# A change to a kernel

A Trainium2 kernel in Tile. Each change is traced through the code before it is run; then its result is given, and at the end why.

## The inputs

From the reference program:

~~~python
D_MODEL = 2048
BATCH = 1
SEQ = 256
DEPTH = 2
HEAD_DIM = 128
MIX_WIDTH = D_MODEL
N_HEADS_DIFF = MIX_WIDTH // 2 // HEAD_DIM
DIFF_QK_DIM = HEAD_DIM // 2
N_HEADS_SWA = MIX_WIDTH // 2 // HEAD_DIM
N_KV_SWA = N_HEADS_SWA // 4
WINDOW = 128
BLOCK = 128
D_FF = 4 * D_MODEL
ROPE_THETA = 10000.0
EPS = 1e-6
N_MOD = 6
DIFF_W = N_HEADS_DIFF * HEAD_DIM
SWA_Q_W = N_HEADS_SWA * HEAD_DIM
SWA_KV_W = N_KV_SWA * HEAD_DIM
IN_WIDTH = 3 * DIFF_W + SWA_Q_W + 2 * SWA_KV_W
kernel_name = "hymba_style_diffattn_swa_encoder"
_drawn_inputs = setup_inputs
def setup_inputs(seed: int = 0) -> dict:
    key = jax.random.key(seed)
    ks = jax.random.split(key, 16)
    nrm = jax.random.normal
    x = nrm(ks[0], (BATCH, SEQ, D_MODEL), jnp.float32)
    c = nrm(ks[1], (BATCH, D_MODEL), jnp.float32)
    offsets = jax.random.randint(ks[2], (BATCH, 1), 0, SEQ, dtype=jnp.int32)
    positions = (offsets + jnp.arange(SEQ, dtype=jnp.int32)[None, :]).astype(jnp.int32)
    ada_w = nrm(ks[3], (DEPTH, D_MODEL, N_MOD * D_MODEL), jnp.float32) * (0.5 * D_MODEL ** -0.5)
    ada_b = nrm(ks[4], (DEPTH, N_MOD * D_MODEL), jnp.float32) * 0.1
    norm_mix = 1.0 + 0.05 * nrm(ks[5], (DEPTH, D_MODEL), jnp.float32)
    w_in = nrm(ks[6], (DEPTH, D_MODEL, IN_WIDTH), jnp.float32) * (D_MODEL ** -0.5)
    diff_lambda = nrm(ks[7], (DEPTH, 4, DIFF_QK_DIM), jnp.float32) * 0.1
    diff_subln = 1.0 + 0.05 * nrm(ks[8], (DEPTH, HEAD_DIM), jnp.float32)
    swa_sink = nrm(ks[9], (DEPTH, N_HEADS_SWA), jnp.float32)
    w_out = nrm(ks[10], (DEPTH, MIX_WIDTH, D_MODEL), jnp.float32) * (MIX_WIDTH ** -0.5)
    norm_mlp = 1.0 + 0.05 * nrm(ks[11], (DEPTH, D_MODEL), jnp.float32)
    w_up = nrm(ks[12], (DEPTH, D_MODEL, D_FF), jnp.float32) * (D_MODEL ** -0.5)
    w_down = nrm(ks[13], (DEPTH, D_FF, D_MODEL), jnp.float32) * (D_FF ** -0.5)
    final_norm = 1.0 + 0.05 * nrm(ks[14], (D_MODEL,), jnp.float32)
    return {"x": x, "c": c, "positions": positions, "ada_w": ada_w, "ada_b": ada_b,
            "norm_mix": norm_mix, "w_in": w_in, "diff_lambda": diff_lambda,
            "diff_subln": diff_subln, "swa_sink": swa_sink, "w_out": w_out,
            "norm_mlp": norm_mlp, "w_up": w_up, "w_down": w_down, "final_norm": final_norm}
def setup_inputs(seed=0):
    import zlib
    import numpy as np
    out = dict(_drawn_inputs(seed))
    spreads = {}
    factors = {'norm_mix': 5.131, 'diff_subln': 4.892, 'swa_sink': 8.0}
    for name, (base, spread) in spreads.items():
        noise = np.random.default_rng([zlib.crc32(name.encode()), seed]).standard_normal(out[name].shape)
        drawn = base * np.exp(spread * noise) if base else spread * noise
        out[name] = __import__('jax').numpy.asarray(drawn.astype(out[name].dtype))
    for name, factor in factors.items():
        out[name] = (out[name] * factor).astype(out[name].dtype)
    return out
~~~

## The kernel

This version passes the check below.

~~~python
import math
from collections import deque
from contextlib import ExitStack
import numpy as np
import concourse.bass as bass
import concourse.tile as tile
from concourse import mybir
from concourse._compat import with_exitstack
F32 = mybir.dt.float32
F32R = mybir.dt.float32r
BF16 = mybir.dt.bfloat16
I32 = mybir.dt.int32
AF = mybir.ActivationFunctionType
ALU = mybir.AluOpType
AX = mybir.AxisListType.X
PSUM = bass.MemoryType.PSUM
P = 128
S = 256
D = 2048
DEPTH = 2
NCH = D // P
FF = 4 * D
EPS = 1e-6
QA, KA, VA, QB, KB, VB = 0, 1024, 2048, 3072, 4096, 4352
HEADS = 8
DQK = 64
SLICES = {(0, 0): (256, 512, 512, 512, 256), (0, 3): (512,) * 4, (1, 0): (512,) * 4, (1, 3): (512,) * 4}
RAW = 1024
TAIL = 2
GIN = [2, 4, 4, 6]
GUP = [8, 8]
RAWB, WB = 6, 7
R0, R1, R2, R3 = (1.0, 1.0, 1.0), (0.55, 0.55, 0.65, 0.65), (0.75, 0.75, 0.75), (0.6, 0.6, 0.6, 0.6)
RATES = [dict(zip(("win", "qb", "wout"), R0)), R1, dict(zip(("win", "qb", "wout"), R2)), R3]
NEG = -1.0e30
_TWO_PI = 2.0 * math.pi
def _cw_parts():
    parts, rest = [], _TWO_PI
    for bits in (8, 8, 8):
        e = math.floor(math.log2(rest))
        q = 2.0 ** (e - bits + 1)
        p = math.floor(rest / q) * q
        parts.append(p)
        rest -= p
    parts.append(float(np.float32(rest)))
    return parts
def shape_constants():
    cst = np.zeros((P, 3 * P + 16), np.float32)
    i = np.arange(P)
    cst[:, :P] = np.eye(P, dtype=np.float32)
    q, k = i[:, None], i[None, :]
    cst[:, P : 2 * P] = np.where(k <= q, 0.0, NEG)
    cst[:, 2 * P : 3 * P] = np.where(k >= q, 0.0, NEG)
    inv_a = (10000.0 ** (-np.arange(0, 64, 2) / 64)).astype(np.float32)
    inv_b = (10000.0 ** (-np.arange(0, 128, 2) / 128)).astype(np.float32)
    cst[:, 3 * P + 0] = inv_a[i % 32]
    cst[:, 3 * P + 1] = inv_b[i % 64]
    cst[:, 3 * P + 2] = np.where(i % 64 < 32, -1.0, 1.0)
    cst[:, 3 * P + 3] = np.where(i < 64, -1.0, 1.0)
    return cst
@with_exitstack
def encoder_trunk(
    ctx: ExitStack,
    tc: tile.TileContext,
    x, c, positions, ada_w, ada_b, norm_mix, w_in, diff_lambda, diff_subln,
    swa_sink, w_out, norm_mlp, w_up, w_down, final_norm, consts, out,
):
    nc = tc.nc
    def pool(name, bufs=1, **kw):
        return ctx.enter_context(tc.tile_pool(name=name, bufs=bufs, **kw))
    cp = pool("cp")
    bp = pool("bp", 48)
    rawp = pool("rawp", RAWB)
    wp = pool("wp", WB)
    adp = pool("adp", 1)
    tp = pool("tp", 6)
    ep = pool("ep", 4)
    wtp = pool("wtp", 3)
    sp = pool("sp", 4)
    accp = pool("accp", 4, space=PSUM)
    msp = pool("msp", 2, space=PSUM)
    lgp = pool("lgp", 2, space=PSUM)
    uid = [0]
    def nm(s):
        uid[0] += 1
        return f"{s}_{uid[0]}"
    def tmp(shape=(P, 2, S), dt=F32):
        return tp.tile(list(shape), dt, tag="tmp", name=nm("tmp"))
    def bslot(dt=F32R):
        return bp.tile([P, 2, S], dt, tag="b", name=nm("b"))
    def acc_bank():
        return accp.tile([P, 2, S], F32, tag="acc", name=nm("acc"))
    def misc_bank():
        return msp.tile([P, 2, S], F32, tag="misc", name=nm("misc"))
    def small(n, tag):
        return sp.tile([P, n], F32, tag=tag, name=nm(tag))
    def const_tile(shape, name, dt=F32):
        return cp.tile(list(shape), dt, tag=name, name=name)
    def bc(ap):
        return ap.unsqueeze(1).broadcast_to([P, 2, S])
    NV = 2 * NCH + DEPTH
    def staged(n, dt=F32):
        return bslot(dt).rearrange("p a b -> p (a b)")[:, :n]
    cstage = staged(P)[:NV, :]
    nc.sync.dma_start(cstage[:NCH, :], c[0].rearrange("(r q) -> r q", q=P))
    ident = const_tile([P, P], "ident")
    nc.sync.dma_start(ident, consts[:, :P])
    nc.sync.dma_start(cstage[NCH : 2 * NCH, :], final_norm.rearrange("(r q) -> r q", q=P))
    nc.sync.dma_start(cstage[2 * NCH :, :], diff_subln)
    mean_d = const_tile([P, 1], "mean_d")
    nc.vector.memset(mean_d, 1.0 / D)
    mean_h = const_tile([P, 1], "mean_h")
    nc.vector.memset(mean_h, 1.0 / P)
    ones = const_tile([P, 1], "ones")
    nc.vector.memset(ones, 1.0)
    eps = const_tile([P, 1], "eps")
    nc.vector.memset(eps, EPS)
    halfpi = const_tile([P, 1], "halfpi")
    nc.vector.memset(halfpi, 0.5 * math.pi)
    pv = misc_bank()
    nc.tensor.transpose(pv[:, 0, :NV], cstage, ident[:NV, :NV])
    cvec = const_tile([P, NV], "cvec")
    nc.vector.tensor_copy(cvec, pv[:, 0, :NV])
    fin_g = cvec[:, NCH : 2 * NCH]
    c_act = const_tile([P, NCH], "c_act")
    nc.scalar.activation(c_act, cvec[:, :NCH], AF.Exp, scale=-1.0)
    nc.vector.tensor_scalar_add(c_act, c_act, 1.0)
    nc.vector.reciprocal(c_act, c_act)
    nc.vector.tensor_mul(c_act, c_act, cvec[:, :NCH])
    mod = {}
    vecs = []
    def ada_job(l, sec, nsec, c0, width):
        nt = nsec * width // P
        aw = ada_w[l].rearrange("(k p) (s c) -> p k s c", p=P, s=6)
        acc = adp.tile([P, nsec * width], F32, tag="ada", name=nm("ada"))
        per = RAW // (nsec * width)
        for k0 in range(0, NCH, per):
            raw = rawp.tile([P, per, nsec * width], F32, tag="raw", name=nm("araw"))
            for s in range(nsec):
                nc.sync.dma_start(
                    raw[:, :, s * width : (s + 1) * width],
                    aw[:, k0 : k0 + per, sec + s, c0 : c0 + width])
            for j in range(per):
                cc = c_act[:, k0 + j : k0 + j + 1]
                if k0 + j == 0:
                    nc.vector.tensor_scalar_mul(acc, raw[:, j, :], cc)
                else:
                    nc.vector.scalar_tensor_tensor(
                        acc, raw[:, j, :], cc, acc, op0=ALU.mult, op1=ALU.add)
            yield
        m = cp.tile([P, nt], F32, tag="mod", name=nm("mod"), bufs=28)
        for t0 in range(0, nt, 4):
            pm = misc_bank().rearrange("p a b -> p (a b)")
            tn = min(4, nt - t0)
            for t in range(tn):
                nc.tensor.transpose(pm[:, t * P : (t + 1) * P], acc[:, (t0 + t) * P : (t0 + t + 1) * P], ident)
            for t in range(tn):
                nc.scalar.activation(pm[:, t * P : (t + 1) * P], pm[:, t * P : (t + 1) * P], AF.Copy,
                                     accum_out=m[:, t0 + t : t0 + t + 1])
        npc = width // P
        for s in range(nsec):
            ch0 = c0 // P
            mm = m[:, s * npc : (s + 1) * npc]
            b0 = (sec + s) * NCH + ch0
            nc.vector.tensor_add(mm, mm, vecs[l][:, b0 : b0 + npc])
            if sec + s in (1, 4):
                n0 = 96 + (0 if sec + s == 1 else NCH) + ch0
                nc.vector.scalar_tensor_tensor(
                    mm, mm, 1.0, vecs[l][:, n0 : n0 + npc], op0=ALU.add, op1=ALU.mult)
            for t in range(npc):
                mod[(l, sec + s, ch0 + t)] = mm[:, t : t + 1]
    queue = deque()
    credit = [0.0]
    def feed(rate=None):
        credit[0] += rate if rate is not None else 1e9
        while queue and credit[0] >= 1.0:
            try:
                next(queue[0])
                credit[0] -= 1.0
            except StopIteration:
                queue.popleft()
        if not queue:
            credit[0] = 0.0
    def drain_to(n=0):
        while len(queue) > n:
            try:
                next(queue[0])
            except StopIteration:
                queue.popleft()
    def need(l, sec, chunk):
        while (l, sec, chunk) not in mod:
            try:
                next(queue[0])
            except StopIteration:
                queue.popleft()
        return mod[(l, sec, chunk)]
    for l in range(DEPTH):
        for sec in (0, 3):
            c0 = 0
            for width in SLICES[(l, sec)]:
                queue.append(ada_job(l, sec, 2, c0, width))
                c0 += width
            for c0 in range(0, D, 1024):
                queue.append(ada_job(l, sec + 2, 1, c0, 1024))
    feed(4.0)
    pos_i = staged(S, I32)
    nc.sync.dma_start(pos_i, positions[0].partition_broadcast(P))
    rates = const_tile([P, 4], "rates")
    nc.sync.dma_start(rates, consts[:, 3 * P : 3 * P + 4])
    xin = []
    for t in range(2):
        for hf in range(4):
            r = staged(512)
            nc.sync.dma_start(r, x[0, t * P : (t + 1) * P, hf * 512 : (hf + 1) * 512])
            xin.append(r)
    vstage = [staged(P) for l in range(DEPTH)]
    for l in range(DEPTH):
        nc.sync.dma_start(vstage[l][:96, :], ada_b[l].rearrange("(r q) -> r q", q=P))
        nc.sync.dma_start(vstage[l][96:112, :], norm_mix[l].rearrange("(r q) -> r q", q=P))
        nc.sync.dma_start(vstage[l][112:128, :], norm_mlp[l].rearrange("(r q) -> r q", q=P))
    masks = staged(2 * P)
    nc.sync.dma_start(masks, consts[:, P : 3 * P])
    lamw = staged(DEPTH * 4 * DQK)
    nc.sync.dma_start(lamw, diff_lambda.rearrange("l f d -> (l f d)").partition_broadcast(P))
    lamw = lamw.rearrange("p (l f d) -> p l f d", l=DEPTH, f=4)
    sinks = const_tile([P, DEPTH * HEADS], "sinks")
    nc.sync.dma_start(sinks, swa_sink.rearrange("l h -> (l h)").partition_broadcast(P))
    for l in range(DEPTH):
        pv = misc_bank()
        nc.tensor.transpose(pv[:, 0, :P], vstage[l], ident)
        v = const_tile([P, P], f"vecs{l}")
        nc.vector.tensor_copy(v, pv[:, 0, :P])
        vecs.append(v)
    X = []
    for i in range(NCH // 2):
        pt = misc_bank()
        for j in range(2):
            for t in range(2):
                f0 = (2 * i + j) * P
                nc.tensor.transpose(
                    pt[:, j, t * P : (t + 1) * P], xin[4 * t + f0 // 512][:, f0 % 512 : f0 % 512 + P], ident)
        xt = const_tile([P, 2, S], f"x{i}")
        nc.scalar.copy(xt, pt)
        X.append(xt)
    lam_init = [0.8 - 0.6 * math.exp(-0.3 * l) for l in range(DEPTH)]
    identb = const_tile([P, P], "identb", BF16)
    maskb = const_tile([P, 2 * P], "maskb", BF16)
    subln = const_tile([P, DEPTH], "subln")
    neglam = const_tile([P, DEPTH], "neglam")
    rot = {}
    def attention_tables():
        nc.vector.tensor_copy(identb, ident)
        nc.vector.tensor_copy(maskb, masks)
        for l in range(DEPTH):
            nc.vector.tensor_scalar_mul(
                subln[:, l : l + 1], cvec[:, 2 * NCH + l : 2 * NCH + l + 1], 1.0 - lam_init[l])
        for l in range(DEPTH):
            pr = tmp()
            sm = small(2, "lam")
            for i in range(2):
                nc.vector.tensor_mul(pr[:, i, :DQK], lamw[:, l, 2 * i, :], lamw[:, l, 2 * i + 1, :])
                nc.vector.tensor_reduce(sm[:, i : i + 1], pr[:, i, :DQK], axis=AX, op=ALU.add)
            nc.scalar.activation(sm, sm, AF.Exp)
            nc.vector.scalar_tensor_tensor(
                neglam[:, l : l + 1], sm[:, 1:2], -lam_init[l], sm[:, 0:1],
                op0=ALU.add, op1=ALU.subtract)
        posf = tmp()
        nc.vector.tensor_copy(posf[:, 0, :], pos_i)
        parts = _cw_parts()
        magic = 1.5 * 2.0 ** 23
        for which, col in (("a", 0), ("b", 1)):
            ang = tmp()
            kk = tmp()
            a, k = ang[:, 0, :], kk[:, 0, :]
            nc.vector.tensor_scalar_mul(a, posf[:, 0, :], rates[:, col : col + 1])
            nc.vector.tensor_scalar(k, a, 1.0 / _TWO_PI, magic, op0=ALU.mult, op1=ALU.add)
            nc.vector.tensor_scalar_add(k, k, -magic)
            for part in parts:
                nc.vector.scalar_tensor_tensor(a, k, -part, a, op0=ALU.mult, op1=ALU.add)
            nc.vector.tensor_scalar(a, a, math.pi * (1 - 2e-7), -math.pi * (1 - 2e-7), op0=ALU.min, op1=ALU.max)
            sin_t = const_tile([P, S], f"sin_{which}")
            cos_t = const_tile([P, S], f"cos_{which}")
            nc.scalar.activation(sin_t, a, AF.Sin)
            nc.scalar.activation(k, a, AF.Abs)
            last_sin = nc.scalar.activation(cos_t, k, AF.Sin, scale=-1.0, bias=halfpi)
            nc.vector.tensor_scalar_mul(sin_t, sin_t, rates[:, 2 + col : 3 + col])
            rot[which] = (cos_t, sin_t)
        with tc.issue_after(last_sin.ins):
            nc.scalar.preload_act_table_set("natural_log_exp_and_others")
    def split(raw, n):
        hi = wp.tile([P, n], F32R, tag="whl", name=nm("whi"))
        lo = wp.tile([P, n], F32R, tag="whl", name=nm("wlo"))
        nc.scalar.copy(hi, raw)
        nc.vector.tensor_tensor(lo, raw, hi.bitcast(F32), op=ALU.subtract)
        return hi, lo
    def mm3(o, lh, rh, first, last):
        (lhi, llo), (rhi, rlo) = lh, rh
        nc.tensor.matmul(o, lhsT=lhi, rhs=rhi, start=first, stop=False, skip_group_check=True)
        nc.tensor.matmul(o, lhsT=lhi, rhs=rlo, start=False, stop=False, skip_group_check=True)
        nc.tensor.matmul(o, lhsT=llo, rhs=rhi, start=False, stop=last, skip_group_check=True)
    def gemm(w, c0, width, rows, acts, kind, rate):
        wv = w.rearrange("(k p) n -> p k n", p=P)
        nb = width // 256
        banks = [acc_bank() for _ in range(nb)]
        per = min(max(RAW // width, 1), len(rows))
        n = len(rows)
        nf = {"f": width // P, "t": 0, "ft": 2}[kind]
        def emit(chunks):
            ops = []
            for ki, hi, lo in chunks:
                ahi, alo, aj = acts[ki]
                ops.append((ki == 0, ki == n - 1, hi, lo, (ahi[:, aj, :], alo[:, aj, :])))
            for t in range(nf):
                fs = slice(t * P, (t + 1) * P)
                for first, last, hi, lo, a2 in ops:
                    mm3(banks[t // 2][:, t % 2, :], (hi[:, fs], lo[:, fs]), a2,
                        first and t % 2 == 0, last and t % 2 == 1)
            if kind == "f":
                return
            for tt in range(2):
                ts = slice(tt * P, (tt + 1) * P)
                for hf in range(max(width // 512, 1)):
                    cs = slice(hf * 512, (hf + 1) * 512) if kind == "t" else slice(256, 512)
                    for first, last, hi, lo, a2 in ops:
                        if kind == "t":
                            o = banks[tt * (width // 512) + hf].rearrange("p a b -> p (a b)")
                            mm3(o, (a2[0][:, ts], a2[1][:, ts]), (hi[:, cs], lo[:, cs]), first, last)
                        else:
                            mm3(banks[1][:, tt, :], (a2[0][:, ts], a2[1][:, ts]),
                                (hi[:, cs], lo[:, cs]), first and tt == 0, last and tt == 1)
        held = []
        for u in range(0, n, per):
            raw = rawp.tile([P, per, width], F32, tag="raw", name=nm("raw"))
            nc.sync.dma_start(raw, wv[:, rows[u] : rows[u] + per, c0 : c0 + width])
            for j in range(per):
                held.append((u + j, *split(raw[:, j, :], width)))
            if n - TAIL < u + per < n:
                feed(rate)
                continue
            emit(held)
            held = []
            feed(rate)
        return banks
    def settle(banks, accs, last):
        res = []
        for i, b in enumerate(banks):
            if last:
                t = tmp()
                if accs is None:
                    nc.scalar.copy(t, b)
                else:
                    nc.vector.tensor_add(t, b, accs[i])
                res.append(t)
            elif accs is None:
                a = bslot(F32)
                nc.scalar.copy(a, b)
                res.append(a)
            else:
                nc.vector.tensor_add(accs[i], b, accs[i])
                res.append(accs[i])
        return res
    def hilo(src, alloc):
        hi, lo = alloc(), alloc()
        nc.scalar.copy(hi, src)
        nc.vector.tensor_tensor(lo, src, hi.bitcast(F32), op=ALU.subtract)
        return hi, lo
    def rope(xs, which):
        cos_t, sin_t = rot[which]
        sw = tmp()
        step = 32 if which == "a" else 64
        for g in range(0, P, 2 * step):
            nc.scalar.copy(sw[g : g + step], xs[g + step : g + 2 * step])
            nc.scalar.copy(sw[g + step : g + 2 * step], xs[g : g + step])
        nc.vector.tensor_mul(sw, sw, bc(sin_t))
        nc.vector.tensor_mul(xs, xs, bc(cos_t))
        nc.vector.tensor_add(xs, xs, sw)
        return hilo(xs, bslot)
    def rstd_of(ms, n):
        y, a = small(4, "ny")[:, :n], small(4, "na")[:, :n]
        nc.scalar.activation(a, ms, AF.Ln, bias=eps)
        nc.scalar.activation(y, a, AF.Exp, scale=-0.5)
        nc.vector.tensor_mul(a, y, y)
        nc.vector.scalar_tensor_tensor(a, ms, EPS, a, op0=ALU.add, op1=ALU.mult)
        nc.vector.tensor_scalar(a, a, -0.5, 1.5, op0=ALU.mult, op1=ALU.add)
        return y, a
    ssq = [None, None]
    def square_sum(i):
        if i == NCH // 2 - 1:
            ssq[0] = misc_bank()
        if i == 0:
            ssq[1] = cp.tile([P, 2, S], F32, tag="ssq", name=nm("ssq"))
            nc.scalar.activation(ssq[1], X[0], AF.Square)
            return
        sq = tmp()
        nc.scalar.activation(sq, X[i], AF.Square)
        nc.vector.tensor_add(ssq[1], ssq[1], sq)
        if i < NCH // 2 - 1:
            return
        for j in range(2):
            for t in range(2):
                nc.tensor.matmul(
                    ssq[0][:, 0, t : t + 1], lhsT=ssq[1][:, j, t * P : (t + 1) * P], rhs=mean_d,
                    start=j + t == 0, stop=j + t == 2, skip_group_check=True)
    def rstd_cols():
        y, a = rstd_of(ssq[0][:, 0, :2], 2)
        nc.vector.tensor_mul(y, y, a)
        return y
    def spread(cols, n):
        pb = misc_bank().rearrange("p a b -> p (a b)")
        for t in range(n):
            nc.tensor.matmul(pb[:, t * P : (t + 1) * P],
                             lhsT=cols[:, t : t + 1].broadcast_to([P, P]), rhs=ident,
                             start=True, stop=True)
        return pb
    def rstd_cols_of_input():
        ms = small(8, "ms")
        for t in range(2):
            for hf in range(4):
                sq = tmp((P, 512))
                nc.scalar.activation(sq, xin[4 * t + hf], AF.Square,
                                     accum_out=ms[:, 4 * t + hf : 4 * t + hf + 1])
        m = small(2, "m")
        nc.vector.tensor_reduce(m, ms.rearrange("p (t f) -> p t f", t=2), axis=AX, op=ALU.add)
        nc.vector.tensor_scalar_mul(m, m, 1.0 / D)
        y, a = rstd_of(m, 2)
        nc.vector.tensor_mul(y, y, a)
        return y
    def norm_x(cols=None):
        pb = spread(rstd_cols() if cols is None else cols, 2)
        r = cp.tile([P, S], F32, tag="rstd", name=nm("rstd"))
        nc.scalar.copy(r, pb[:, :S])
        return r
    def modulate(l, sec, i, rstd):
        t, v = tmp(), tmp()
        hi = bslot()
        lo = bslot()
        nc.vector.tensor_mul(t, X[i], bc(rstd))
        for j in range(2):
            G, sh = need(l, sec + 1, 2 * i + j), need(l, sec, 2 * i + j)
            nc.scalar.activation(hi[:, j, :], t[:, j, :], AF.Identity, scale=G, bias=sh)
            nc.scalar.activation(v[:, j, :], t[:, j, :], AF.Identity, scale=G, bias=sh)
        nc.vector.tensor_tensor(lo, v, hi.bitcast(F32), op=ALU.subtract)
        return hi, lo
    def transpose_hilo(wt, alloc_tmp):
        pt = misc_bank()
        for qb in range(2):
            for kb in range(2):
                nc.tensor.transpose(
                    pt[:, kb, qb * P : (qb + 1) * P], wt[:, qb, kb * P : (kb + 1) * P], ident)
        return hilo(pt, alloc_tmp)
    def tmpr():
        return wtp.tile([P, 2, S], F32R, tag="wT", name=nm("wT"))
    def av(o, vtiles, col, wT, first, last):
        for kb in range(2):
            vhi, vlo = vtiles[kb]
            mm3(o, (vhi[:, col : col + P], vlo[:, col : col + P]),
                (wT[0][:, kb, :], wT[1][:, kb, :]), first and kb == 0, last and kb == 1)
    def diff_pair(l, i, q, k, v):
        o = misc_bank()
        for t in range(2):
            head = 2 * i + t
            mx, s, r = small(4, "mx"), small(4, "s"), small(4, "r")
            es = []
            for m in range(2):
                ps = slice(m * DQK, (m + 1) * DQK)
                lg = lgp.tile([P, 2, S], F32, tag="lg", name=nm("lg"))
                for qb in range(2):
                    qs = slice(qb * P, (qb + 1) * P)
                    mm3(lg[:, qb, :], (q[0][ps, t, qs], q[1][ps, t, qs]),
                        (k[0][ps, t, :], k[1][ps, t, :]), qb == 0, qb == 1)
                nc.vector.tensor_reduce(mx[:, 2 * m : 2 * m + 2], lg, axis=AX, op=ALU.max)
                nc.vector.tensor_scalar_mul(mx[:, 2 * m : 2 * m + 2], mx[:, 2 * m : 2 * m + 2], -(DQK ** -0.5))
                e = ep.tile([P, 2, S], F32, tag="e", name=nm("e"))
                for qb in range(2):
                    z = 2 * m + qb
                    nc.scalar.activation(e[:, qb, :], lg[:, qb, :], AF.Exp, scale=DQK ** -0.5,
                                         bias=mx[:, z : z + 1], accum_out=s[:, z : z + 1])
                es.append(e)
            nc.vector.reciprocal(r, s)
            nc.vector.tensor_scalar_mul(r[:, 2:4], r[:, 2:4], neglam[:, l : l + 1])
            for qb in range(2):
                nc.scalar.activation(es[0][:, qb, :], es[0][:, qb, :], AF.Copy, scale=r[:, qb : qb + 1])
                nc.vector.scalar_tensor_tensor(
                    es[0][:, qb, :], es[1][:, qb, :], r[:, 2 + qb : 3 + qb], es[0][:, qb, :],
                    op0=ALU.mult, op1=ALU.add)
            wT = transpose_hilo(es[0], tmpr)
            av(o[:, t, :], v[head // 4], (head % 4) * P, wT, t == 0, t == 1)
        of, sq = tmp((P, 2 * S)), tmp((P, 2 * S))
        o = o.rearrange("p a b -> p (a b)")
        nc.scalar.copy(of, o)
        nc.scalar.activation(sq, of, AF.Square)
        pm = misc_bank()
        for t in range(4):
            nc.tensor.matmul(pm[:, 0, t : t + 1], lhsT=sq[:, t * P : (t + 1) * P], rhs=mean_h,
                             start=True, stop=True)
        y, a = rstd_of(pm[:, 0, :4], 4)
        nc.vector.tensor_mul(y, y, a)
        pb = spread(y, 4)
        nc.vector.scalar_tensor_tensor(
            of, of, subln[:, l : l + 1], pb, op0=ALU.mult, op1=ALU.mult)
        return hilo(of.rearrange("p (a b) -> p a b", a=2), bslot)
    def swa_pair(l, i, q, k, v):
        g = i // 2
        scale = P ** -0.5
        o = misc_bank()
        for t in range(2):
            head = 2 * i + t
            sink = sinks[:, l * HEADS + head : l * HEADS + head + 1]
            mx, s, es = small(2, "mx"), small(2, "s"), small(2, "es")
            lg = lgp.tile([P, 2, S], F32, tag="lg", name=nm("lg"))
            for qb in range(2):
                qs = slice(qb * P, (qb + 1) * P)
                mm3(lg[:, qb, :], (q[0][:, t, qs], q[1][:, t, qs]),
                    (k[0][:, g, :], k[1][:, g, :]), qb == 0, False)
                kb = 1 - qb
                nc.tensor.matmul(lg[:, qb, kb * P : (kb + 1) * P], lhsT=identb,
                                 rhs=maskb[:, qb * P : (qb + 1) * P],
                                 start=False, stop=qb == 1, skip_group_check=True)
            nc.vector.tensor_reduce(mx, lg, axis=AX, op=ALU.max)
            nc.vector.tensor_scalar(mx, mx, scale, sink, op0=ALU.mult, op1=ALU.max)
            nc.vector.tensor_scalar_mul(mx, mx, -1.0)
            e = ep.tile([P, 2, S], F32, tag="e", name=nm("e"))
            for qb in range(2):
                nc.scalar.activation(e[:, qb, :], lg[:, qb, :], AF.Exp, scale=scale,
                                     bias=mx[:, qb : qb + 1], accum_out=s[:, qb : qb + 1])
            nc.scalar.activation(es, mx, AF.Exp, bias=sink)
            nc.vector.tensor_add(s, s, es)
            nc.vector.reciprocal(s, s)
            for qb in range(2):
                nc.vector.tensor_scalar_mul(e[:, qb, :], e[:, qb, :], s[:, qb : qb + 1])
            wT = transpose_hilo(e, tmpr)
            av(o[:, t, :], v, g * P, wT, t == 0, t == 1)
        return hilo(o, bslot)
    def chunks_of(pairs):
        return [(hi, lo, j) for hi, lo in pairs for j in range(2)]
    def grouped_gemm(w, blocks, groups, get_act, rate, on_group=None):
        accs = [None] * len(blocks)
        k0 = 0
        for gi, gn in enumerate(groups):
            last = gi == len(groups) - 1
            if on_group is not None:
                on_group(gi)
            rows = list(range(k0, k0 + gn))
            acts = [get_act(kk) for kk in rows]
            k0 += gn
            for bi, (c0, width, kind, finish) in enumerate(blocks):
                banks = gemm(w, c0, width, rows, acts, kind, rate)
                if last:
                    finish(banks, accs[bi])
                else:
                    accs[bi] = settle(banks, accs[bi], False)
    def residual(banks, l, sec, i0, final):
        for b, bank in enumerate(banks):
            for j in range(2):
                ch = 2 * (i0 + b) + j
                nc.vector.scalar_tensor_tensor(
                    X[i0 + b][:, j, :], bank[:, j, :], need(l, sec, ch), X[i0 + b][:, j, :],
                    op0=ALU.mult, op1=ALU.add)
            if final:
              with tc.high_priority():
                  square_sum(i0 + b)
    def mixer(l, groups, sliced):
        rstd = norm_x(rstd_cols_of_input() if l == 0 else None)
        hc = {}
        def get_h(kk):
            i = kk // 2
            if i not in hc:
                hc[i] = modulate(l, 0, i, rstd)
                if l == 0 and i == 0:
                    attention_tables()
            return (*hc[i], kk % 2)
        qkv = {}
        def fin_kv(banks, accs):
            s = settle(banks, accs, True)
            qkv["kb"] = rope(s[0], "b")
            vt = hilo(s[1], bslot)
            qkv["vb"] = [(vt[0][:, tt, :], vt[1][:, tt, :]) for tt in range(2)]
        def fin_rot(name, which):
            def f(banks, accs):
                qkv[name] = [rope(t, which) for t in settle(banks, accs, True)]
                if name == "qa":
                    for i in range(4):
                        mixed.append(diff_pair(l, i, qkv["qa"][i], qkv["ka"][i], qkv["va"]))
                elif name == "qb":
                    for i in range(4):
                        mixed.append(swa_pair(l, i, qkv["qb"][i], qkv["kb"], qkv["vb"]))
            return f
        def fin_va(banks, accs):
            if accs is None:
                hl = [hilo(b, bslot) for b in banks]
            else:
                hl = [hilo(t, bslot) for t in settle(banks, accs, True)]
            fl = [tuple(t.rearrange("p a b -> p (a b)") for t in p) for p in hl]
            qkv["va"] = [[fl[tt * 2 + hf] for tt in range(2)] for hf in range(2)]
        mixed = []
        blocks = [
            (KB, 512, "ft", fin_kv),
            (KA, 1024, "f", fin_rot("ka", "a")),
            (VA, 1024, "t", fin_va),
            (QA, 1024, "f", fin_rot("qa", "a")),
        ]
        grouped_gemm(w_in[l], blocks, groups, get_h, sliced["win"])
        grouped_gemm(w_in[l], [(QB, 1024, "f", fin_rot("qb", "b"))], [NCH], get_h, sliced["qb"])
        for part in range(2):
            acts = chunks_of(mixed[4 * part : 4 * part + 4])
            rows = list(range(8 * part, 8 * part + 8))
            for nb in range(2):
                banks = gemm(w_out[l], nb * 1024, 1024, rows, acts, "f", sliced["wout"])
                residual(banks, l, 2, nb * 4, part == 1)
    def mlp(l, groups, rates):
        rstd = norm_x()
        hc = {}
        def get_h(kk):
            i = kk // 2
            if i not in hc:
                hc[i] = modulate(l, 3, i, rstd)
            return (*hc[i], kk % 2)
        u = []
        def fin_up(banks, accs):
            for bi, b in enumerate(banks):
                r = tmp()
                if accs is None:
                    nc.scalar.activation(r, b, AF.Relu)
                    nc.scalar.activation(r, r, AF.Square)
                else:
                    nc.vector.tensor_add(r, b, accs[bi])
                    f = r.rearrange("p a b -> p (a b)")
                    nc.vector.scalar_tensor_tensor(f, f, 0.0, f, op0=ALU.max, op1=ALU.mult)
                u.append(hilo(r, bslot))
        def up(ncols, c0, groups, rate):
            grouped_gemm(w_up[l], [(c0 + j, 1024, "f", fin_up) for j in range(0, ncols, 1024)],
                         groups, get_h, rate)
        def down(half, rate):
            acts = chunks_of(u[16 * half : 16 * half + 16])
            rows = list(range(32 * half, 32 * half + 32))
            for nb in range(2):
                banks = gemm(w_down[l], nb * 1024, 1024, rows, acts, "f", rate)
                residual(banks, l, 5, nb * 4, half == 1)
        for half in range(2):
            up(4096, 4096 * half, groups if half == 0 else [NCH], rates[2 * half])
            down(half, rates[2 * half + 1])
    mixer(0, GIN, RATES[0])
    mlp(0, GUP, RATES[1])
    mixer(1, [NCH], RATES[2])
    mlp(1, [NCH], RATES[3])
    rfin = rstd_cols()
    for i in range(NCH // 2):
        for j in range(2):
            ch = 2 * i + j
            if ch % 2:
                nc.vector.tensor_scalar_mul(X[i][:, j, :], X[i][:, j, :], fin_g[:, ch : ch + 1])
            else:
                nc.scalar.mul(X[i][:, j, :], X[i][:, j, :], fin_g[:, ch : ch + 1])
    for t in range(2):
        tk = slice(t * P, (t + 1) * P)
        r = rfin[:, t : t + 1]
        for b in range(4):
            po = acc_bank().rearrange("p a b -> p (a b)")
            for j in range(4):
                ch = 4 * b + j
                nc.tensor.transpose(po[:, j * P : (j + 1) * P], X[ch // 2][:, ch % 2, tk], ident)
            ot = tmp((P, 512))
            if b % 2:
                nc.scalar.activation(ot, po, AF.Copy, scale=r)
            else:
                nc.vector.tensor_scalar_mul(ot, po, r)
            nc.sync.dma_start(out[0, tk, b * 512 : (b + 1) * 512], ot)
_INS = ["x", "c", "positions", "ada_w", "ada_b", "norm_mix", "w_in", "diff_lambda",
        "diff_subln", "swa_sink", "w_out", "norm_mlp", "w_up", "w_down", "final_norm"]
def kernel(**inputs):
    import concourse.bacc as bacc
    from concourse.bass_utils import run_bass_kernel_spmd
    nc = bacc.Bacc("TRN2", target_bir_lowering=False, num_devices=1)
    arrays, args = {}, []
    for name in _INS + ["consts"]:
        a = shape_constants() if name == "consts" else np.ascontiguousarray(inputs[name])
        arrays[f"in_{name}_dram"] = a
        args.append(nc.dram_tensor(f"in_{name}_dram", a.shape, mybir.dt.from_np(a.dtype),
                                   kind="ExternalInput").ap())
    args.append(nc.dram_tensor("out_0_dram", (1, S, D), F32, kind="ExternalOutput").ap())
    with tile.TileContext(nc) as tc:
        encoder_trunk(tc, *args)
    r = run_bass_kernel_spmd(nc, [arrays], core_ids=[0])
    return r.results[0]["out_0_dram"]
~~~

## The check

Each version is built for the chip and then run in the instruction-level simulator with its race detector on. The run must end, and the outputs must be finite and agree with the reference within bounds. A version can fail by a data race, a semaphore race, a deadlock, NaN or inf, wrong values, a read of memory that it has not written, or a refusal by the build. The simulator fills memory that was never written with NaN and refuses most reads of bytes that still belong to an earlier tile. Tile gives a tile its slot at its first write; tiles of one tag take their slots in the order in which the code first writes them, while other ready work may be reordered; a deadlock over slots is found when the kernel is built.

## Change 1, to the kernel above

~~~diff
--- before.py
+++ after.py
@@ -29,7 +29,7 @@
 TAIL = 2
 GIN = [2, 4, 4, 6]
 GUP = [8, 8]
-RAWB, WB = 6, 7
+RAWB, WB = 7, 8
 R0, R1, R2, R3 = (1.0, 1.0, 1.0), (0.55, 0.55, 0.65, 0.65), (0.75, 0.75, 0.75), (0.6, 0.6, 0.6, 0.6)
 RATES = [dict(zip(("win", "qb", "wout"), R0)), R1, dict(zip(("win", "qb", "wout"), R2)), R3]
 NEG = -1.0e30
@@ -69,7 +69,7 @@
     def pool(name, bufs=1, **kw):
         return ctx.enter_context(tc.tile_pool(name=name, bufs=bufs, **kw))
     cp = pool("cp")
-    bp = pool("bp", 48)
+    bp = pool("bp", 44)
     rawp = pool("rawp", RAWB)
     wp = pool("wp", WB)
     adp = pool("adp", 1)
@@ -373,8 +373,9 @@
             nc.scalar.copy(sw[g + step : g + 2 * step], xs[g : g + step])
         nc.vector.tensor_mul(sw, sw, bc(sin_t))
         nc.vector.tensor_mul(xs, xs, bc(cos_t))
-        nc.vector.tensor_add(xs, xs, sw)
-        return hilo(xs, bslot)
+        r = bslot(F32)
+        nc.vector.tensor_add(r, xs, sw)
+        return r
     def rstd_of(ms, n):
         y, a = small(4, "ny")[:, :n], small(4, "na")[:, :n]
         nc.scalar.activation(a, ms, AF.Ln, bias=eps)
@@ -441,20 +442,19 @@
             nc.scalar.activation(v[:, j, :], t[:, j, :], AF.Identity, scale=G, bias=sh)
         nc.vector.tensor_tensor(lo, v, hi.bitcast(F32), op=ALU.subtract)
         return hi, lo
-    def transpose_hilo(wt, alloc_tmp):
+    def transposed(wt):
         pt = misc_bank()
         for qb in range(2):
             for kb in range(2):
                 nc.tensor.transpose(
                     pt[:, kb, qb * P : (qb + 1) * P], wt[:, qb, kb * P : (kb + 1) * P], ident)
-        return hilo(pt, alloc_tmp)
-    def tmpr():
-        return wtp.tile([P, 2, S], F32R, tag="wT", name=nm("wT"))
+        wT = wtp.tile([P, 2, S], F32, tag="wT", name=nm("wT"))
+        nc.scalar.copy(wT, pt)
+        return wT
     def av(o, vtiles, col, wT, first, last):
         for kb in range(2):
-            vhi, vlo = vtiles[kb]
-            mm3(o, (vhi[:, col : col + P], vlo[:, col : col + P]),
-                (wT[0][:, kb, :], wT[1][:, kb, :]), first and kb == 0, last and kb == 1)
+            nc.tensor.matmul(o, lhsT=vtiles[kb][:, col : col + P], rhs=wT[:, kb, :],
+                             start=first and kb == 0, stop=last and kb == 1, skip_group_check=True)
     def diff_pair(l, i, q, k, v):
         o = misc_bank()
         for t in range(2):
@@ -466,8 +466,8 @@
                 lg = lgp.tile([P, 2, S], F32, tag="lg", name=nm("lg"))
                 for qb in range(2):
                     qs = slice(qb * P, (qb + 1) * P)
-                    mm3(lg[:, qb, :], (q[0][ps, t, qs], q[1][ps, t, qs]),
-                        (k[0][ps, t, :], k[1][ps, t, :]), qb == 0, qb == 1)
+                    nc.tensor.matmul(lg[:, qb, :], lhsT=q[ps, t, qs], rhs=k[ps, t, :],
+                                     start=qb == 0, stop=qb == 1, skip_group_check=True)
                 nc.vector.tensor_reduce(mx[:, 2 * m : 2 * m + 2], lg, axis=AX, op=ALU.max)
                 nc.vector.tensor_scalar_mul(mx[:, 2 * m : 2 * m + 2], mx[:, 2 * m : 2 * m + 2], -(DQK ** -0.5))
                 e = ep.tile([P, 2, S], F32, tag="e", name=nm("e"))
@@ -483,7 +483,7 @@
                 nc.vector.scalar_tensor_tensor(
                     es[0][:, qb, :], es[1][:, qb, :], r[:, 2 + qb : 3 + qb], es[0][:, qb, :],
                     op0=ALU.mult, op1=ALU.add)
-            wT = transpose_hilo(es[0], tmpr)
+            wT = transposed(es[0])
             av(o[:, t, :], v[head // 4], (head % 4) * P, wT, t == 0, t == 1)
         of, sq = tmp((P, 2 * S)), tmp((P, 2 * S))
         o = o.rearrange("p a b -> p (a b)")
@@ -510,8 +510,8 @@
             lg = lgp.tile([P, 2, S], F32, tag="lg", name=nm("lg"))
             for qb in range(2):
                 qs = slice(qb * P, (qb + 1) * P)
-                mm3(lg[:, qb, :], (q[0][:, t, qs], q[1][:, t, qs]),
-                    (k[0][:, g, :], k[1][:, g, :]), qb == 0, False)
+                nc.tensor.matmul(lg[:, qb, :], lhsT=q[:, t, qs], rhs=k[:, g, :],
+                                 start=qb == 0, stop=False, skip_group_check=True)
                 kb = 1 - qb
                 nc.tensor.matmul(lg[:, qb, kb * P : (kb + 1) * P], lhsT=identb,
                                  rhs=maskb[:, qb * P : (qb + 1) * P],
@@ -528,7 +528,7 @@
             nc.vector.reciprocal(s, s)
             for qb in range(2):
                 nc.vector.tensor_scalar_mul(e[:, qb, :], e[:, qb, :], s[:, qb : qb + 1])
-            wT = transpose_hilo(e, tmpr)
+            wT = transposed(e)
             av(o[:, t, :], v, g * P, wT, t == 0, t == 1)
         return hilo(o, bslot)
     def chunks_of(pairs):
@@ -573,8 +573,9 @@
         def fin_kv(banks, accs):
             s = settle(banks, accs, True)
             qkv["kb"] = rope(s[0], "b")
-            vt = hilo(s[1], bslot)
-            qkv["vb"] = [(vt[0][:, tt, :], vt[1][:, tt, :]) for tt in range(2)]
+            vt = bslot(F32)
+            nc.scalar.copy(vt, s[1])
+            qkv["vb"] = [vt[:, tt, :] for tt in range(2)]
         def fin_rot(name, which):
             def f(banks, accs):
                 qkv[name] = [rope(t, which) for t in settle(banks, accs, True)]
@@ -586,11 +587,14 @@
                         mixed.append(swa_pair(l, i, qkv["qb"][i], qkv["kb"], qkv["vb"]))
             return f
         def fin_va(banks, accs):
-            if accs is None:
-                hl = [hilo(b, bslot) for b in banks]
-            else:
-                hl = [hilo(t, bslot) for t in settle(banks, accs, True)]
-            fl = [tuple(t.rearrange("p a b -> p (a b)") for t in p) for p in hl]
+            fl = []
+            for i, b in enumerate(banks):
+                t = bslot(F32)
+                if accs is None:
+                    nc.scalar.copy(t, b)
+                else:
+                    nc.vector.tensor_add(t, b, accs[i])
+                fl.append(t.rearrange("p a b -> p (a b)"))
             qkv["va"] = [[fl[tt * 2 + hf] for tt in range(2)] for hf in range(2)]
         mixed = []
         blocks = [
~~~

### Trace

1. The hunks, in order.
- `RAWB, WB = 7, 8`: tag `raw` goes from 6 to 7 slots, tag `whl` from 7 to 8.
- `bp = pool("bp", 44)`: tag `b` drops from 48 to 44 slots of 2 KiB.
- `rope`: the sum goes to one F32 `bslot` tile `r`; no hi/lo pair.
- `transposed`: one F32 `wT` tile, one `nc.scalar.copy` from a misc bank.
- `av`: one fp32 matmul per `kb` instead of three.
- `diff_pair` and `swa_pair`: logits from one fp32 matmul per `qb`, in tag `lg` banks.
- `fin_kv`: `vt` is one F32 slot; `qkv["vb"]` is a list of two slices.
- `fin_va`: one F32 slot per bank, copied or added from `accs`.

2. Space. A `raw` tile is `[P, per, width]` with per*width at most 1024, so 4 KiB; a `whl` tile of width 1024 is also 4 KiB. The change is +4 KiB (`raw`), +4 KiB (`whl`), and 4 * 2 = -8 KiB (`b`), net 0 bytes. In KiB per partition: b 88, raw 28, whl 32, ada 4, tmp 12, e 8, wT 6, sum 178. The `cp` tiles are eight `x` at 2048 B (16384), `ssq` 2048, `rstd` 1024, sin/cos 4096, `vecs` 1024, `ident` 512, `identb` 256, `maskb` 512, `mod` 28 * 32 = 896, small ones about 550: 27.3 thousand bytes. `sp` adds nine tags * 4 * 32 = 1152 B. The total is about 205.8 KiB, against the roughly 208 KiB the Trainium skill's SBUF page leaves after descriptor scratch. The total did not move.

3. Are the new matmul operands legal? `q[ps, t, qs]` is fp32, 64 partitions starting at 0 or 64, 128 columns; `k[ps, t, :]` is fp32 with the same partitions and 256 columns. The output `lg[:, qb, :]` is 256 fp32 values, half a bank. Fp32 operands already go through PE in `spread` and `square_sum`. For `av`, `vtiles[kb]` is `[P, 512]` for `va` (col up to 384) and `[P, 256]` for `vb` (col 0 or 128), so every slice is 128 wide and inside.

4. Accumulation flags. In `diff_pair`, `qb == 0` starts and clears the bank's bits; `qb == 1` writes columns 256 to 511 with clear bits and overwrites. In `swa_pair` the mask matmul follows on written columns and adds. In `av`, `first and kb == 0` is true only for t=0; t=1 writes the other half with clear bits. The Trainium skill's PSUM page states this rule: one first flag per bank, disjoint columns later. The values are as intended, and a single fp32 product replaces the three-part split.

5. Names. `qkv["qa"]` is a list of four tiles and `qkv["kb"]` one tile, matching `q[ps, ...]` and `k[:, g, :]`. `fl[tt * 2 + hf]` follows the "t" bank order `banks[tt * (width // 512) + hf]`. `r` in `rope` is written whole by `tensor_add` before any matmul. `mixed` still receives `hilo` pairs for `chunks_of`. Removed `tmpr` and `transpose_hilo` have no remaining caller.

6. Do 44 slots of `b` hold mixer 0? In the last of `GIN`, h is 8 pairs = 16 and the accs are 2+4+4+4 = 14, total 30. Each finish adds F32 tiles one for one against freed accs: kv +2 -2, ka +4 -4, va +4 -4, qa +4 -4. Then `diff_pair` adds 8 tiles of `mixed`: at most 38. The QB stage holds 16 + 2 + 8 + 4 = 30. The mixer fits easily; with the old pairs it reached 44.

7. Does mlp 0 fit? This function was not edited. `hc` caches `modulate` results: i = 0..7, each `hi` and `lo` from `bslot`, 16 tiles. They are read again by `up(4096, 4096 * half, ...)` with half == 1, through `if i not in hc`. So all 16 stay live past `down(0, ...)`.

8. `up` for half 0 has blocks j = 0, 1024, 2048, 3072, each 1024 wide, so 4 banks. With `GUP = [8, 8]`, group 0 stores 16 accs (`a = bslot(F32)`), with h at 8: 24. Group 1 raises h to 16: 32 live. `fin_up` then does `u.append(hilo(r, bslot))` per bank, 2 tiles each.
- Block 0: +8 for u, -4 accs: 36.
- Block 1: 40.
- Block 2: 44.
- Block 3: 4 more accs are released as 8 u tiles arrive: 48 needed.
Without the accs the sum is the same: h 16 + u 32 = 48. That was exactly the old pool size.

9. Can any of those 48 be released before the last u tile is written? The u tiles are read by `down`: `acts = chunks_of(u[0:16])`, and both `nb` in `range(2)` read every row. The nb=0 gemm takes all four banks of `accp` (`nb = width // 256` = 4) and keeps them until rows 0 to 31 are accumulated, the last of which needs u[15]. The nb=1 gemm gets its banks only after `residual` reads those. So even u[0] cannot see its last reader finish before u[15] exists. Reordering the ready matmuls of nb=0 forward does not help, nor can it get banks while `up` still needs them.

10. Can h be released instead? Its last readers are the half 1 `up` matmuls. Tag `acc` banks are first written in code order, and those belonging to half 1 come after both `down(0)` gemms. Those need u[14] and u[15]. The h tiles remain.

11. By hand: slots 1 to 16 are h, 17 to 44 are u[0] to u[13] (28 tiles). `hi` of u[14] is the 45th live tile. Its slot waits on a reader in `down` nb=1 or `up` half 1, and each of these waits on u[14]. The cycle closes. Extra `raw` and `whl` slots belong to other tags and give nothing to `b`.

12. Weighing. The attention edits hold on operands, flags and space. The pool cut was sized to the mixer, whose demand fell, while mlp still needs 48 tiles of tag `b` together. The shortage of 4 slots is independent of schedule and arises while Tile allocates slots at build time, before any numeric comparison. The forecast is a deadlock over `b` slots in the first `mlp`, at the hi/lo tiles of u[14].

Verdict before the run: it deadlocks (chance of passing: 3 in 100).

### Result

The version deadlocked.

~~~text
DeadlockException: Deadlock detected!
Tile b_1273_7420 (needed by I-7422, InstTensorCopy from kernel.py::364) is waiting for a slot of tag 'b' of pool 'bp' (bufs=44); all of that tag's slots are held by b_1068_6167, b_1069_6168, b_1072_6177, b_1073_6178, b_1076_6187, b_1077_6188, b_1093_6259, b_1094_6260, b_1130_6530, b_1131_6531, b_1133_6537, b_1134_6538, b_1136_6544, b_1137_6545, b_1139_6551, b_1140_6552, b_1174_6814, b_1175_6815, b_1177_6821, b_1178_6822, b_1180_6828, b_1181_6829, b_1183_6835, b_1184_6836, b_1218_7098, b_1219_7099, b_1221_7105, b_1222_7106, b_1224_7112, b_1225_7113, b_1227_7119, b_1228_7120, b_1267_7406, b_1268 [cut]
Tile whi_1404_8484 (needed by I-8486, InstTensorCopy from kernel.py::293) is waiting for a slot of tag 'whl' of pool 'wp' (bufs=8); all of that tag's slots are held by whi_1386_8344, whi_1390_8378, whi_1393_8408, whi_1397_8418, wlo_1387_8345, wlo_1391_8379, wlo_1394_8409, wlo_1398_8419.
Tile raw_1428_8708 (needed by I-8709, InstDMACopy from kernel.py::334) is waiting for a slot of tag 'raw' of pool 'rawp' (bufs=7); all of that tag's slots are held by raw_1403_8482, raw_1407_8516, raw_1410_8546, raw_1414_8580, raw_1418_8614, raw_1421_8644, raw_1425_8678.
If the tiles on a line above must be live at the same time, raise bufs= for their tag or give some of them another tag.
  line 685, in kernel: with tile.TileContext(nc) as tc:
~~~

## Trying a fix

Steps 8 to 11 found this: b_1273_7420, whose copy is InstTensorCopy I-7422, is u[14]'s hi, the 45th live tile where bp has bufs=44. The whl (bufs=8) and raw (bufs=7) lines follow. The repair needs 48 b slots, paid for by unused attention slots.

~~~diff
--- before.py
+++ after.py
@@ -70,11 +70,11 @@
         return ctx.enter_context(tc.tile_pool(name=name, bufs=bufs, **kw))
     cp = pool("cp")
-    bp = pool("bp", 44)
+    bp = pool("bp", 48)
     rawp = pool("rawp", RAWB)
     wp = pool("wp", WB)
     adp = pool("adp", 1)
     tp = pool("tp", 6)
-    ep = pool("ep", 4)
-    wtp = pool("wtp", 3)
+    ep = pool("ep", 2)
+    wtp = pool("wtp", 1)
     sp = pool("sp", 4)
     accp = pool("accp", 4, space=PSUM)
~~~

With 48 slots, h's 16 and u's 32 tiles fit. This adds 8 KiB; two fewer e slots and two fewer wT slots return 8 KiB, so the total stays near 205.8 KiB with RAWB, WB = 7, 8 kept. A head needs at most two e tiles and one wT, and each later one waits only on earlier readers. The remaining risk is a fault in the fp32 attention matmuls that the simulator never reached; it looks small. Chance of passing: 92 in 100.

The patched version passed the check.

The run confirms that 48 `b` slots build and that the fp32 attention passes; on a chip the patched version was not run. The patch cures the fault for the check. The cause's "unused attention slots" is too strong: four `e` and three `wT` slots could overlap work of neighbouring heads. Part of that overlap is given up, while `RAWB, WB = 7, 8` stays. The cuts of `ep` and `wtp` were not tested alone.

## Why change 1 failed

The deciding rule is that a tile waits until a slot of its tag frees, which comes from the message and the slot rules of the check. A tag therefore needs as many slots as the largest set of tiles that must be live together, over every phase that uses it. Before the change, `bp = pool("bp", 48)` met the first `mlp`'s need exactly, with none to spare.

On a chip. The build stops while the instructions are being ordered, so no program exists and nothing reaches a chip.

The trace in hindsight. The forecast was right, and steps 8 to 11 decided it. Recounted, the 32, 36, 40, 44 and 48 of step 8 and the 205.8 KiB of step 2 hold. The failing run stopped at the build, so nothing of steps 3 to 5 was simulated. The patched version keeps the attention edits as they were and passed, which bears out their operands, flags and names for the check. It also keeps the total of step 2: 8 KiB more for `b`, 8 KiB less for `e` and `wT`.

To carry over. When a pool's `bufs` is cut because one phase now needs fewer tiles, recount the peak of live tiles in every other phase that shares the tag, including cached tiles that a later pass reads again.
